# A change to a kernel

A Trainium2 kernel in Tile. Each change is traced through the code before it is run; then its result is given, and at the end why.

## The inputs

From the reference program:

~~~python
D_MODEL = 1024
BATCH = 1
SEQ = 1024
DEPTH = 1
MEM_LEN = 256
SSM_WIDTH = D_MODEL // 2
SSM_GROUP = 16
SSM_GROUPS = SSM_WIDTH // SSM_GROUP
SSM_STATE = 64
SSM_LOG_STEP_MIN = math.log(1e-3)
SSM_LOG_STEP_MAX = math.log(1e-1)
GLA_WIDTH = D_MODEL - SSM_WIDTH
GLA_HEADS = 4
GLA_DV = GLA_WIDTH // GLA_HEADS
GLA_DK = GLA_DV // 2
GLA_KEY_WIDTH = GLA_HEADS * GLA_DK
GLA_GATE_RANK = 16
GLA_TAU = 16.0
GLA_CHUNK = 16
MIX_WIDTH = SSM_WIDTH + GLA_WIDTH
IN_COLS = SSM_WIDTH + 2 * GLA_KEY_WIDTH + 2 * GLA_WIDTH + GLA_GATE_RANK
MEM_HEADS = 4
MEM_HEAD_DIM = D_MODEL // MEM_HEADS
D_FF = 4 * D_MODEL
DN_ALPHA = (2.0 * DEPTH) ** 0.25
DN_BETA = (8.0 * DEPTH) ** -0.25
LN_EPS = 1e-5
kernel_name = "hybrid_s5_gla_memxattn_deepnorm"
~~~

The reference program's inputs, by name, type and shape:

~~~text
x: float32 [1, 1024, 1024]
mem: float32 [1, 256, 1024]
emb_ln_g: float32 [1024]
emb_ln_b: float32 [1024]
mem_ln_g: float32 [1024]
mem_ln_b: float32 [1024]
w_in: float32 [1, 1024, 2064]
ssm_lam_re: float32 [1, 32, 64]
ssm_lam_im: float32 [1, 32, 64]
ssm_log_step: float32 [1, 32]
ssm_b_re: float32 [1, 32, 64, 16]
ssm_b_im: float32 [1, 32, 64, 16]
ssm_c_re: float32 [1, 32, 16, 64]
ssm_c_im: float32 [1, 32, 16, 64]
ssm_d: float32 [1, 32, 16]
w_glu: float32 [1, 512, 512]
b_glu: float32 [1, 512]
w_gate_up: float32 [1, 16, 256]
b_gate: float32 [1, 256]
gla_norm_g: float32 [1, 512]
w_out: float32 [1, 1024, 1024]
ln1_g: float32 [1, 1024]
ln1_b: float32 [1, 1024]
w_mq: float32 [1, 1024, 1024]
w_mkv: float32 [1, 1024, 2048]
w_mo: float32 [1, 1024, 1024]
ln2_g: float32 [1, 1024]
ln2_b: float32 [1, 1024]
w_ff1: float32 [1, 1024, 4096]
w_ff2: float32 [1, 4096, 1024]
ln3_g: float32 [1, 1024]
ln3_b: float32 [1, 1024]
~~~

## The kernel

This version passes the check below. Parts that the changes do not touch are left out, as marked.

~~~python
from contextlib import ExitStack, contextmanager
import concourse.bass as bass
import concourse.tile as tile
from concourse import mybir
from concourse._compat import with_exitstack
F32 = mybir.dt.float32
F32R = mybir.dt.float32r
I32 = mybir.dt.int32
U8 = mybir.dt.uint8
AF = mybir.ActivationFunctionType
ALU = mybir.AluOpType
AX = mybir.AxisListType
PSUM = bass.MemoryType.PSUM
DRAM = bass.MemoryType.DRAM
P = 128
D = 1024
SEQ = 1024
NT = SEQ // P
MEM = 256
NG = 32
NJ = NG // 2
SH = 16
T = 8
EPS = 1e-5
ALPHA = 2.0 ** 0.25
TAU = 16.0
LEVELS = (1, 2, 4, 8, 16, 32, 64)
MAGIC = 12582912.0
FP = 30
FA = 2.6
FB = 4
FT = 4
LIGHT = 191
MT = 64
ML = 15
GE = 2.6
GA = 8.0
MW = 3
MV0 = 3
MO0 = 2
MWR = 4
MWU = 7
MQK = 3
MVV = 11
MW1 = 3
MV1 = 3
MO1 = 3
MQ0 = 255
ON = 206
MWA = 15
LAGO = 3
MWS = 11
MW0 = 13
MD = 255
MU1 = 89
LEADU = 4
EDGE = 8
RE = 160
OE = 16
PP = 0
# ... lines 61 to 68 left out
TE = 1
CM = 255
GLN = 53
KE = 32
GD = (0,)
GB = 5.0
GC = 15
# ... lines 76 to 84 left out
):
    nc = tc.nc
    V = nc.vector
    A = nc.scalar
    G = nc.gpsimd
    PE = nc.tensor
# ... lines 91 to 93 left out
    NGRP = 16
    dram = ctx.enter_context(tc.tile_pool(name="dram", bufs=1, space=DRAM))
    h0_d = dram.tile([SEQ, D], F32, name="h0_d")
    u_d = dram.tile([512, T, P], F32, name="u_d")
    y_d = dram.tile([512, T, P], F32, name="y_d")
    gk_d = dram.tile([P, 2, SEQ], F32, name="gk_d")
    v_d = dram.tile([SEQ, 512], F32, name="v_d")
    sr_d = dram.tile([SEQ, 512], F32, name="sr_d")
    a_d = dram.tile([D, D], F32, name="a_d")
    vw_d = dram.tile([D, D], F32, name="vw_d")
    g_d = dram.tile([7, NGRP, P, 512], F32, name="g_d")
    p1_d = dram.tile([EDGE, P, 512], F32, name="p1_d")
    taps_d = dram.tile([NJ // 2, SH, 2, 2, 2 * P], F32, name="taps_d")
    const = ctx.enter_context(tc.tile_pool(name="const", bufs=1))
    small = ctx.enter_context(tc.tile_pool(name="small", bufs=4))
    rowp = ctx.enter_context(tc.tile_pool(name="rowp", bufs=1))
    rawp = ctx.enter_context(tc.tile_pool(name="rawp", bufs=4))
    wp = ctx.enter_context(tc.tile_pool(name="wp", bufs=5))
    arena = ctx.enter_context(tc.tile_pool(name="arena", bufs=9))
    stage = ctx.enter_context(tc.tile_pool(name="stage", bufs=2))
    psp = ctx.enter_context(tc.tile_pool(name="psp", bufs=2, space=PSUM))
    def slot(name, shape, dtype=F32):
        return arena.tile(shape, dtype, tag="s", name=name)
    def bank(tag="d", shape=(P, 512)):
        return psp.tile(list(shape), F32, tag=tag, bufs={"d": 3, "s": 3, "g": 2}[tag], name="ps_" + tag)
    def traced(e):
        return next(i for i in reversed(nc.cur_bb.bb.instructions) if i.engine == e.engine)
    @contextmanager
    def behind(*ins):
        with ExitStack() as z:
            for i in ins or (traced(V),):
                z.enter_context(tc.issue_after(i))
            yield
    def ts(e, o, i, s1, s2=None, op0=ALU.mult, op1=None):
        if s2 is None:
            e.tensor_scalar(out=o, in0=i, scalar1=s1, scalar2=None, op0=op0)
        else:
            e.tensor_scalar(out=o, in0=i, scalar1=s1, scalar2=s2, op0=op0, op1=op1)
    def tt(e, o, a, b, op):
        e.tensor_tensor(out=o, in0=a, in1=b, op=op)
    def stt(e, o, a, s, b, op0, op1):
        e.scalar_tensor_tensor(out=o, in0=a, scalar=s, in1=b, op0=op0, op1=op1)
    def act(o, i, f=AF.Copy, **kw):
        A.activation(out=o, in_=i, func=f, **kw)
    def split(hi, lo, src, scale=None, e=nc.vector):
        if scale is None:
            act(hi, src)
            tt(e, lo, src, hi.bitcast(F32), ALU.subtract)
        else:
            act(hi, src, scale=scale)
            stt(V, lo, src, scale, hi.bitcast(F32), ALU.mult, ALU.subtract)
    P3 = ((0, 0), (0, 1), (1, 0))
    def mm3(o, lhs, rhs, first, last, more=False):
        for n, (i, j) in enumerate(P3):
            PE.matmul(o, lhs(i), rhs(j), start=first and n == 0, stop=last and n == 2, skip_group_check=more)
    def rsqrt1(y, v, eps, t):
        vh, w = t[:, 0:1], t[:, 1:2]
        ts(V, vh, v, eps, -0.5, ALU.add, ALU.mult)
        ts(V, y.bitcast(I32), vh.bitcast(I32), -0.5, 1597463007.0 - 2.0 ** 30 - 2.0 ** 22, ALU.mult, ALU.add)
        for _ in range(3):
            stt(V, w, y, vh, y, ALU.mult, ALU.mult)
            stt(V, y, w, 1.5, y, ALU.add, ALU.mult)
    def rsqrt_n(y, v, eps, t):
        n = y.shape[1]
        vh, w = t[:, 0:n], t[:, n:2 * n]
        ts(V, vh, v, eps, -0.5, ALU.add, ALU.mult)
        ts(V, y.bitcast(I32), vh.bitcast(I32), -0.5, 1597463007.0 - 2.0 ** 30 - 2.0 ** 22, ALU.mult, ALU.add)
        for _ in range(3):
            tt(V, w, y, y, ALU.mult)
            tt(V, w, w, vh, ALU.mult)
            stt(V, y, w, 1.5, y, ALU.add, ALU.mult)
    ident = const.tile([P, P], F32, name="ident")
    G.memset(ident, 0.0)
    G.affine_select(out=ident, in_=ident, compare_op=ALU.not_equal, fill=1.0, base=0,
                    pattern=[[-1, P]], channel_multiplier=1)
    def eng(bits, i):
        return V if bits >> i & 1 else G
    def weight(src, shape, e=nc.vector, hl=None):
        raw = rawp.tile(shape, F32, tag="raw", name="raw")
        nc.sync.dma_start(out=raw, in_=src)
        if hl is None:
            hl = wp.tile([P, 2] + list(shape[1:]), F32R, tag="w", name="hl")
        split(hl[:, 0], hl[:, 1], raw, e=e)
        return hl
    def wcols(src, k0, c0, e=nc.vector, hl=None):
        return weight(src[k0 * P:(k0 + 2) * P, c0:c0 + 512].rearrange("(k p) n -> p k n", p=P), [P, 2, 512], e, hl)
    def ln_rows(g, b):
        r = rowp.tile([P, 2, D], F32, tag="row", name="row")
        for i, v in enumerate((g, b)):
            if len(v.shape) == 1:
                v = v.rearrange("(o n) -> o n", o=1)
            nc.sync.dma_start(out=r[:, i, :], in_=v.to_broadcast([P, D]))
        return r
    def norm_stats(xt, st=None):
        mv = small.tile([P, 2], F32, tag="mv", name="mv")
        tq = small.tile([P, 4], F32, tag="tq", name="tq")
        half_done = st is not None
        if not half_done:
            st = small.tile([P, 2, 6], F32, tag="st", name="st")
        for i in range(1 if half_done else 0, 2):
            V.bn_stats(out=st[:, i, :], in_=xt[:, i * 512:(i + 1) * 512])
        V.bn_aggr(out=mv, in_=st)
        rsqrt1(tq[:, 0:1], mv[:, 1:2], EPS, tq[:, 1:3])
        return mv, tq
    def layer_norm(xt, rows, light=False, st=None, alone=False):
        mv, tq = norm_stats(xt, st)
        lo_, hi_ = slice(0, 512), slice(512, D)
        if alone:
            stt(V, xt, xt, mv[:, 0:1], rows[:, 0, :], ALU.subtract, ALU.mult)
            stt(V, xt, xt, tq[:, 0:1], rows[:, 1, :], ALU.mult, ALU.add)
            return
        if light:
            stt(V, xt[:, lo_], xt[:, lo_], mv[:, 0:1], rows[:, 0, lo_], ALU.subtract, ALU.mult)
            stt(V, tq[:, 3:4], mv[:, 0:1], -1.0, tq[:, 0:1], ALU.mult, ALU.mult)
            act(xt[:, hi_], xt[:, hi_], AF.Identity, scale=tq[:, 0:1], bias=tq[:, 3:4])
            tt(G, xt[:, hi_], xt[:, hi_], rows[:, 0, hi_], ALU.mult)
        else:
            stt(V, xt, xt, mv[:, 0:1], rows[:, 0, :], ALU.subtract, ALU.mult)
            act(xt[:, hi_], xt[:, hi_], scale=tq[:, 0:1])
        stt(V, xt[:, lo_], xt[:, lo_], tq[:, 0:1], rows[:, 1, lo_], ALU.mult, ALU.add)
        tt(G, xt[:, hi_], xt[:, hi_], rows[:, 1, hi_], ALU.add)
    def transposes(src_ap, dst):
        for b in range(2):
            pt = bank("s", (P, 4, P))
            for j in range(4):
                PE.transpose(pt[:, j, :], src_ap(4 * b + j), ident)
            hi, lo = dst(b)
            split(hi, lo, pt)
    act(small.tile([P, 1], F32, tag="sm2", name="a0"), ident[:, 0:1], AF.Tanh)
    mrow = slot("mrow", [P, 4, D])
    mnT = slot("mnT", [P, 2, 8, MEM], F32R)
    prm_s = slot("prm", [P, 4096])
    gbr = mrow[0:16, 0, 0:P]
    gb = mrow[:, 0, P:P + 16]
    for mt in range(2):
        nc.sync.dma_start(out=mrow[:, 2 + mt, :], in_=mem[mt * P:(mt + 1) * P, :])
    for i, v in enumerate((mem_ln_g, mem_ln_b)):
        nc.scalar.dma_start(out=gbr[8 * i:8 * i + 8, :], in_=v.rearrange("(k p) -> k p", p=P))
    gps = bank("g")
# ... lines 233 to 237 left out
        mv, tq = norm_stats(xm)
# ... lines 239 to 254 left out
    lst = const.tile([P, 2], F32, name="lst")
# ... lines 256 to 259 left out
    G.tensor_copy(out=pm[64:80, :].rearrange("j (g p) -> j g p", g=2),
                  in_=lst[64:80, :].unsqueeze(2).to_broadcast([16, 2, 64]))
# ... lines 262 to 266 left out
    def h0(k, hl):
        return h0T[k // 4][hl][:, k % 4, :]
    class Filler:
        def __init__(self, *streams):
            self.streams = list(streams)
        def __iter__(self):
            for z in self.streams:
                yield from z
        def run(self, us=1e9):
            while us > 0 and self.streams:
                c = next(self.streams[0], None)
                if c is None:
                    self.streams.pop(0)
                else:
                    us -= c
    def alternate(*streams):
        streams = [(iter(z), n) for z, n in streams]
        while streams:
            for z in list(streams):
                for _ in range(z[1]):
                    c = next(z[0], None)
                    if c is None:
                        streams.remove(z)
                        break
                    yield c
    def mem_w(c0):
        bits = {0: MW, D: MV0}.get(c0, MV1 if c0 >= D else MW1)
        return [weight(w_mkv[kk * 512:(kk + 1) * 512, c0:c0 + 256].rearrange("(k p) n -> p k n", p=P), [P, 4, 256],
                       eng(bits, kk))
                for kk in range(2)]
    def mem_proj(ws):
        ps = bank("d", (P, 2, MEM))
        for dk in range(2):
            for k in range(8):
                mm3(ps[:, dk, :], lambda i: ws[k // 4][:, i, k % 4, dk * P:(dk + 1) * P],
                    lambda j: mnT[:, j, k, :], k == 0, k == 7)
            yield 2.6
        o = stage.tile([P, 2, 2, MEM], F32R, tag="kv", bufs=1, name="kvT")
        split(o[:, 0], o[:, 1], ps)
        return o
    def mem_load(h):
        ws = mem_w(h * 256)
        raws = []
        for ch in range(2):
            raw = rawp.tile([P, 4, 256], F32, tag="raw", name="wq")
            nc.sync.dma_start(out=raw, in_=w_mq[ch * 512:(ch + 1) * 512, h * 256:(h + 1) * 256]
                              .rearrange("(k p) n -> p k n", p=P))
            raws.append(raw)
        return ws, raws
    def mem_wqT(raw, tag):
        wq = wp.tile([P, 2, 2, 512], F32R, tag="w", name="wqT")
        for dk in range(2):
            ps = bank(tag, (P, 4, P))
            for ck in range(4):
                PE.transpose(ps[:, ck, :], raw[:, ck, dk * P:(dk + 1) * P], ident)
            split(wq[:, 0, dk, :], wq[:, 1, dk, :], ps.rearrange("p a c -> p (a c)"))
        return wq
    def mem_stream(heads, tag, room=None):
        nxt = mem_load(heads[0])
        yield 0
        for h in heads:
# ... lines 328 to 334 left out
            for r0 in range(0, D, 256):
# ... lines 336 to 341 left out
                st = stage.tile([P, 2, MEM], F32, tag="rt", bufs=3, name="ast")
# ... lines 343 to 352 left out
            for n in range(2):
                for mt in range(2):
# ... lines 355 to 359 left out
                    st = (prm_s[:, z:z + 512] if room is not None and z
                          else stage.tile([P, 512], F32, tag="rt", bufs=3, name="vst"))
# ... lines 362 to 365 left out
    def z_block(w, tok, t, epi):
        po = bank()
        for k in range(8):
            mm3(po, lambda i: tok(h0(k, i), t), lambda j: w[k // 2][:, j, k % 2, :], k == 0, k == 7)
        epi(t, po)
    def z_tm(w, tok, epi):
        for t in range(NT):
            z_block(w, tok, t, epi)
    def tok_block(ap, t):
        return ap[:, t * P:(t + 1) * P]
    def tok_stride(ap, t):
        return ap.rearrange("p (c t) -> p t c", t=T)[:, t, :]
    def load_x(tk):
        nc.sync.dma_start(out=xs[tk // 4][:, tk % 4, :], in_=x[tk * P:(tk + 1) * P, :])
# ... lines 380 to 382 left out
    for tk in range(4):
        load_x(tk)
    fill.run(F2)
    rows = ln_rows(emb_ln_g, emb_ln_b)
    fill.run(F3)
    h0T = [[slot(f"h0T{kh}{hl}", [P, 4, SEQ], F32R) for hl in range(2)] for kh in range(2)]
    fill.run()
    wr = [wcols(w_in, 2 * kp, 1536, eng(MWR, kp)) for kp in range(4)]
    xs.append(slot("xs1", [P, 4, D]))
    ng = prm_s[:, 2944:3456]
    nc.sync.dma_start(out=ng, in_=gla_norm_g.to_broadcast([P, 512]))
    act(ng, ng, scale=0.5)
    srs = []
    def r_epi(t, po):
        th_ = stage.tile([P, 512], F32, tag="rt", bufs=3, name="rt")
        act(th_, po, AF.Tanh, scale=0.5)
        if srs:
            srs.pop()()
        stt(V, th_, th_, 1.0, po, ALU.add, ALU.mult)
        tt(eng(RE, t), th_, th_, ng, ALU.mult)
        srs.append(lambda: nc.scalar.dma_start(out=sr_d[t * P:(t + 1) * P, :], in_=th_))
    def embed(tk):
        xt = xs[tk // 4][:, tk % 4, :]
        layer_norm(xt, rows, LIGHT >> tk & 1)
        transposes(lambda k: xt[:, k * P:(k + 1) * P],
                   lambda b: tuple(h0T[b][hl][:, :, tk * P:(tk + 1) * P] for hl in range(2)))
        nc.scalar.dma_start(out=h0_d[tk * P:(tk + 1) * P, :], in_=xt)
    bglu = const.tile([P, 4], F32, name="bglu")
    bgate = const.tile([P, 2], F32, name="bgate")
    for tk in range(3):
        embed(tk)
        load_x(tk + 4)
        if tk == PP:
            pps = bank("g")
            PE.transpose(pps[:, 0:P], pm, ident)
            act(prm_s[:, 0:96], pps[:, 0:96])
            act(bglu, pps[:, 96:100], scale=0.5)
            act(bgate, pps[:, 100:102])
            cps = bank("g", (P, 2, 4, 64))
            for ri in range(2):
                for i in range(4):
                    for g in range(2):
                        PE.matmul(cps[64 * g:64 * g + 64, ri, i, :], cn[:, ri, i, :],
                                  ident.rearrange("p (j g h) -> p g j h", g=2, h=SH)[:, g], start=True, stop=True)
            act(prm_s[:, 2432:2944], cps.rearrange("p r i n -> p (r i n)"))
        if tk:
            z_block(wr, tok_block, tk - 1, r_epi)
    scr = prm_s[:, 0:1024].rearrange("p (a j) -> p a j", j=NJ)
    scr_n = [0]
    def pt(n=1):
        i = scr_n[0]
        scr_n[0] += n
        return scr[:, i, :] if n == 1 else scr[:, i:i + n, :]
    e = V
    prm = pt(6)
    lr, li, ls = prm[:, 0, :], prm[:, 2, :], prm[:, 4, :]
    cst = prm_s[:, 2432:2944]
    for tk in range(3, NT):
        embed(tk)
# ... lines 442 to 450 left out
    wg = stage.tile([P, 8, 32], F32R, tag="cn", bufs=1, name="wg")
# ... lines 452 to 464 left out
    def gate(th, a):
        po = bank("s")
        PE.matmul(po, wup[a], glr[th], start=True, stop=True)
        t1, t2 = (stage.tile([P, 512], F32, tag="rt", bufs=3, name="gst") for _ in range(2))
        act(t1, po, AF.Abs, bias=bgate[:, a:a + 1])
        act(t1, t1, AF.Exp, scale=-1.0)
        act(t1, t1, AF.Ln, bias=1.0)
        ts(V, t2, po, bgate[:, a:a + 1], 0.0, ALU.add, ALU.min)
        tt(V, t2, t2, t1, ALU.subtract)
        nc.sync.dma_start(out=gk_d[:, a, th * 512:(th + 1) * 512], in_=t2)
    gates = [(th, a) for th in range(2) for a in range(2)]
    par = rowp.tile([P, 2352], F32, tag="row", name="par")
    par_n = [0]
    def keep(*dims):
        n = 1
        for d in dims:
            n *= d
        o = par_n[0]
        par_n[0] += n
        names = "abcd"[:len(dims)]
        return par[:, o:o + n].rearrange("p (" + " ".join(names) + ") -> p " + " ".join(names),
                                         **dict(zip(names, dims)))
# ... lines 487 to 496 left out
    def exp_parts(z):
# ... lines 498 to 501 left out
        ts(e, n, n, MAGIC, op0=ALU.subtract)
# ... lines 503 to 512 left out
        return ex, ex1
    def cmul(e, o_re, o_im, a_re, a_im, b_re, b_im, t):
        tt(e, o_re, a_re, b_re, ALU.mult)
        tt(e, t, a_im, b_im, ALU.mult)
        tt(e, o_re, o_re, t, ALU.subtract)
        tt(e, o_im, a_re, b_im, ALU.mult)
        tt(e, t, a_im, b_re, ALU.mult)
        tt(e, o_im, o_im, t, ALU.add)
# ... lines 521 to 524 left out
    mag, mag1 = exp_parts(zre)
    kk, hh, x2, sn, cm1, cs = (pt() for _ in range(6))
    ts(e, kk, zim, 0.15915494309189535, MAGIC, ALU.mult, ALU.add)
    ts(e, kk, kk, MAGIC, op0=ALU.subtract)
    src = zim
    for c in (6.28125, 0.0019350051879882812, 3.0199159819e-07):
        stt(e, hh, kk, -c, src, ALU.mult, ALU.add)
        src = hh
    ts(e, hh, hh, 0.5)
    tt(e, x2, hh, hh, ALU.mult)
    f = [1.0]
    for i in range(1, 18):
        f.append(f[-1] * i)
    ts(e, sn, x2, -1.0 / f[15])
    for i, sg in ((13, 1), (11, -1), (9, 1), (7, -1), (5, 1), (3, -1)):
        stt(e, sn, sn, sg / f[i], x2, ALU.add, ALU.mult)
    stt(e, sn, sn, 1.0, hh, ALU.add, ALU.mult)
    ts(e, cs, x2, 1.0 / f[16])
    for i, sg in ((14, -1), (12, 1), (10, -1), (8, 1), (6, -1), (4, 1), (2, -1)):
        stt(e, cs, cs, sg / f[i], x2, ALU.add, ALU.mult)
    ts(e, cs, cs, 1.0, op0=ALU.add)
    stt(e, cm1, sn, -2.0, sn, ALU.mult, ALU.mult)
    stt(e, sn, sn, 2.0, cs, ALU.mult, ALU.mult)
    ts(e, cs, cm1, 1.0, op0=ALU.add)
    pw = keep(2, 9, NJ)
    tw = pt(4)
    G.memset(pw[:, 0, 0, :], 1.0)
    G.memset(pw[:, 1, 0, :], 0.0)
    tt(e, pw[:, 0, 1, :], mag, cs, ALU.mult)
    tt(e, pw[:, 1, 1, :], mag, sn, ALU.mult)
    n = 1
    while n < 8:
        bc = [pw[:, r, n, :].unsqueeze(1).to_broadcast([P, n, NJ]) for r in range(2)]
        cmul(e, pw[:, 0, n + 1:2 * n + 1, :], pw[:, 1, n + 1:2 * n + 1, :],
             pw[:, 0, 1:n + 1, :], pw[:, 1, 1:n + 1, :], bc[0], bc[1], tw[:, 0:n, :])
        n *= 2
    m8 = keep(NJ)
    tt(e, m8, mag, mag, ALU.mult)
    tt(e, m8, m8, m8, ALU.mult)
    tt(e, m8, m8, m8, ALU.mult)
    pr, pi_ = cs, sn
    for i in range(3):
        o = (pt(), pt())
        cmul(e, o[0], o[1], pr, pi_, pr, pi_, tw[:, 0, :])
        pr, pi_ = o
    E0 = keep(2, 16, NJ)
    E1 = keep(2, 8, NJ)
    te = pt(8)
    for Et, cnt in ((E0, 16), (E1, 8)):
        G.memset(Et[:, 0, 0, :], 1.0)
        G.memset(Et[:, 1, 0, :], 0.0)
        n = 1
        while n < cnt:
            bc = [z.unsqueeze(1).to_broadcast([P, n, NJ]) for z in (pr, pi_)]
            cmul(e, Et[:, 0, n:2 * n, :], Et[:, 1, n:2 * n, :], Et[:, 0, 0:n, :], Et[:, 1, 0:n, :],
                 bc[0], bc[1], te[:, 0:n, :])
            o = (pt(), pt())
            cmul(e, o[0], o[1], pr, pi_, pr, pi_, tw[:, 0, :])
            pr, pi_ = o
            n *= 2
    order = ExitStack()
    order.enter_context(behind(split_u))
    nre, den, fre, fim = (pt() for _ in range(4))
    tt(e, nre, mag1, cs, ALU.mult)
    tt(e, nre, nre, cm1, ALU.add)
    tt(e, den, lr, lr, ALU.mult)
    tt(e, fre, li, li, ALU.mult)
    tt(e, den, den, fre, ALU.add)
    V.reciprocal(den, den)
    aim = pw[:, 1, 1, :]
    tt(e, fre, nre, lr, ALU.mult)
    tt(e, hh, aim, li, ALU.mult)
    tt(e, fre, fre, hh, ALU.add)
    tt(e, fre, fre, den, ALU.mult)
    tt(e, fim, aim, lr, ALU.mult)
    tt(e, hh, nre, li, ALU.mult)
    tt(e, fim, fim, hh, ALU.subtract)
    tt(e, fim, fim, den, ALU.mult)
    Bb = keep(2, NJ, SH)
    b2 = prm_s[:, 1024:1792].rearrange("p (r j h) -> p r j h", r=3, j=NJ)
    for ri, b in enumerate((ssm_b_re, ssm_b_im)):
        nc.sync.dma_start(out=b2[:, ri], in_=b[0].rearrange("(j g) p h -> (g p) j h", g=2))
    cmul(G, Bb[:, 0], Bb[:, 1], b2[:, 0], b2[:, 1], fre.unsqueeze(2).to_broadcast([P, NJ, SH]),
         fim.unsqueeze(2).to_broadcast([P, NJ, SH]), b2[:, 2])
    mask = const.tile([P, 5, 64], U8, name="mask")
    mk = prm_s[:, 0:5 * P].rearrange("p (a t) -> p a t", a=5)
    ii, jj, xf, gt, ge = (mk[:, i, :] for i in range(5))
    ii, jj = ii.bitcast(I32), jj.bitcast(I32)
    G.iota(ii, pattern=[[1, P]], base=0, channel_multiplier=0)
    G.iota(jj, pattern=[[0, P]], base=0, channel_multiplier=1)
    tt(V, gt, ii, jj, ALU.is_gt)
    tt(V, ii, ii, jj, ALU.bitwise_xor)
    tt(V, xf, ii, gt, ALU.mult)
    def right(ap, s, two):
        return ap.rearrange("p (n w s) -> p n w s", w=2, s=s)[:, :, two, :]
    for li, s in enumerate(LEVELS[:5]):
        ts(V, ge, xf, float(s), op0=ALU.is_ge)
        stt(V, mask[:, li, :].rearrange("p (n s) -> p n s", s=s), right(xf, s, 1), float(2 * s),
            right(ge, s, 1), ALU.is_lt, ALU.mult)
    NB = 2
    class Batch:
        def __init__(self, bt):
            self.bt = bt
            sa = slot("s5", [P, 4096])
            def region(o, pat, **kw):
                n = 1
                for v in kw.values():
                    n *= v
                return sa[:, o:o + n].rearrange(pat, **kw)
            self.uT = region(0, "p (g c) -> p g c", g=2 * NB, c=P)
            self.Mt = region(512, "p (g j n) -> p g j n", j=NB, g=2, n=P)
            self.Wt = region(1024, "p (r j n) -> p r j n", r=2, j=NB, n=P)
            self.wtmp = region(1536, "p (r j n) -> p r j n", r=2, j=NB, n=P)
            self.S = region(1024, "p (r j c) -> p r j c", r=2, j=NB, c=P)
            self.rot = region(2048, "p (r j c) -> p r j c", r=2, j=NB, c=P)
            self.rs = region(2560, "p (r j c) -> p r j c", r=2, j=NB, c=P)
            self.Vt = region(3072, "p (r j t h) -> p r j t h", r=2, j=NB, t=9, h=SH)
            self.tmp = region(3648, "p (j c) -> p j c", j=NB, c=P)
            self.tmp9 = region(0, "p (r j t h) -> p r j t h", r=2, j=NB, t=9, h=SH)
    rows2 = [slice(0, 64), slice(64, 128)]
    def s5_t0(b):
        j0 = b.bt * NB
        js = slice(j0, j0 + NB)
        def outer(e, o, w, a, m, shape, signs):
            shape = [P] + shape
            for r in range(2):
                for q in range(2):
                    tt(e, (o, w)[r][:, q], a(q ^ r).to_broadcast(shape), m(r).to_broadcast(shape), ALU.mult)
            for q in range(2):
                if signs[q]:
                    tt(e, o[:, q], o[:, q], w[:, q], signs[q])
                else:
                    stt(e, o[:, q], o[:, q], -1.0, w[:, q], ALU.mult, ALU.subtract)
        outer(V, b.Vt, b.tmp9, lambda q: C2[:, q, js, :].unsqueeze(2),
              lambda r: pw[:, r, :, js].rearrange("p t j -> p j t").unsqueeze(3), [NB, 9, SH], (ALU.subtract, None))
        w_, t_ = (z.rearrange("p r j (t h) -> p r j t h", t=T) for z in (b.wtmp, b.rs))
        outer(V, w_, t_, lambda q: Bb[:, q, js, :].unsqueeze(2),
              lambda r: pw[:, r, 0:8, js].rearrange("p t j -> p j t")[:, :, ::-1].unsqueeze(3), [NB, T, SH],
              (ALU.subtract, ALU.add))
        w_, t_ = (z.rearrange("p r j (a b) -> p r j a b", a=8) for z in (b.rot, b.S))
        outer(eng(CM, b.bt), w_, t_, lambda q: E0[:, q, :, js].rearrange("p a j -> p j a").unsqueeze(2),
              lambda r: E1[:, r, :, js].rearrange("p a j -> p j a").unsqueeze(3), [NB, 8, 16], (ALU.subtract, ALU.add))
    def s5_t1(b):
        wps = bank("g", (P, 2 * NB, P))
        for r in range(2):
            for j in range(NB):
                PE.transpose(wps[:, r * NB + j, :], b.wtmp[:, r, j, :], ident)
        act(b.Wt.rearrange("p r j n -> p (r j n)"), wps.rearrange("p a n -> p (a n)"))
    def s5_t2(b):
        j0 = b.bt * NB
        taps = b.rs.rearrange("p r j c -> p (r j c)").rearrange("p (j n) -> p j n", j=NB)
        G.memset(taps[0:80, :, 0:P], 0.0)
        tps = [bank("g", (P, NB, P)) for _ in range(2)]
        prs = [slice(64 * gl, 64 * gl + SH) for gl in range(2)]
        for j in range(NB):
            for r in range(2):
# ... lines 681 to 683 left out
        for pr_, z in zip(prs, tps):
            act(taps[pr_, :, P + SH:2 * P], z[pr_, :, SH:P])
            tt(V, taps[pr_, :, P:P + SH], z[pr_, :, 0:SH], ED[pr_, j0:j0 + NB], ALU.add)
        td = taps_d[b.bt]
        for gl in range(2):
            nc.sync.dma_start(out=td[:, gl], in_=taps[64 * gl:64 * gl + SH])
# ... lines 690 to 692 left out
    def s5_m1(b):
        for g in range(2 * NB):
            r0 = (2 * b.bt * NB + g) * SH
            nc.sync.dma_start(out=b.uT[:, g, :], in_=u_d[r0:r0 + SH].rearrange("h t c -> t h c"))
    def s5_m2(b):
        js = slice(b.bt * NB, b.bt * NB + NB)
        rs, rot, tmp, S_, w_ = b.rs, b.rot, b.tmp, b.S, b.wtmp
# ... lines 700 to 718 left out
        tt(V, S_[:, :, :, 1:P], rs[:, :, :, 0:P - 1], ro[0], ALU.mult)
        tt(V, w_[:, :, :, 1:P], rs[:, ::-1, :, 0:P - 1], ro[1], ALU.mult)
        for r in range(2):
            tt(V, S_[:, r, :, 1:P], S_[:, r, :, 1:P], w_[:, r, :, 1:P], (ALU.subtract, ALU.add)[r])
    def s5_m3(b):
        gl1 = b.rs.rearrange("p r j c -> p (r j) c").rearrange("p (j g) c -> p j g c", g=2)
        ys = [bank("s", (P, NB, P)) for _ in range(2)]
        for j in range(NB):
            for gl in range(2):
                PE.matmul(ys[gl][:, j, :], b.Mt[:, gl, j, :], b.uT[:, 2 * j + gl, :], start=True, stop=False)
            for r in range(2):
                for gl in range(2):
                    PE.matmul(ys[gl][:, j, :], b.Vt[rows2[gl], r, j, 1:9, :].rearrange("p t h -> p (t h)"),
                              b.S[rows2[gl], r, j, :], start=False, stop=r == 1)
        for gl, yps in enumerate(ys):
            y_ = gl1[:, :, gl, :]
            act(y_, yps, AF.Square, scale=0.21145921592587034)
            stt(V, y_, y_, 1.0, yps, ALU.add, ALU.mult)
            act(y_, y_, AF.Tanh, scale=0.7978845608028654)
            stt(V, y_, y_, 1.0, yps, ALU.add, ALU.mult)
        gl1 = gl1.rearrange("p j g c -> p (j g) c")
        for g in range(2 * NB):
            r0 = (2 * b.bt * NB + g) * SH
            nc.sync.dma_start(out=y_d[r0:r0 + SH].rearrange("h t c -> t h c"), in_=gl1[:, g, :])
    NBT = NJ // NB
    bat = {}
    def s5(stage_, i):
        if i < NBT:
            if stage_ is s5_t0:
                bat[i] = Batch(i)
            stage_(bat[i])
    s5(s5_t0, 0)
    order.close()
    qk = slot("qk", [P, 4, SEQ])
    G.memset(qk[:, 0, 0:1], 0.0)
    def z_fm(w, fo, th):
        po = bank()
        for k in range(8):
            mm3(po, lambda i: w[k // 2][:, i, k % 2, fo * P:(fo + 1) * P],
                lambda j: h0(k, j)[:, th * 512:(th + 1) * 512], k == 0, k == 7)
        return po
    wgl = []
    def z_stream():
        wqk = []
        for fo in range(4):
            us = stage.tile([P, T, P], F32, tag="kv", bufs=1, name="us")
# ... lines 765 to 782 left out
        for t in range(NT):
# ... lines 784 to 788 left out
            vs = stage.tile([P, 512], F32, tag="rt", bufs=3, name="vs")
# ... lines 790 to 831 left out
    dcl = const.tile([P, 2, NT], F32, name="dcl")
    G.tensor_copy(out=dcl, in_=dc[P])
# ... lines 834 to 838 left out
        def __init__(self, name):
            self.t, self.name = {}, name
        def __call__(self, kh, th):
            if (kh, th) not in self.t:
                self.t[kh, th] = slot(f"{self.name}{kh}{th}", [P, 2, 4, 512], F32R)
            return self.t[kh, th]
        def lhs(self, k, i, t):
            return self(k // 4, t // 4)[:, i, k % 4, (t % 4) * P:(t % 4 + 1) * P]
        def rhs(self, k, j, th):
            return self(k // 4, th)[:, j, k % 4, :]
        def dst(self, t):
            return lambda b: tuple(self(b, t // 4)[:, hl, :, (t % 4) * P:(t % 4 + 1) * P] for hl in range(2))
    ya = Act("y")
    def y_split(th, k):
        hi, lo = (ya(0, th)[:, i, k, :].rearrange("p (c t) -> p c t", t=T) for i in range(2))
        with behind(traced(V), traced(A)):
            split(hi, lo, Y0[:, k, :].rearrange("p (t c) -> p c t", t=T)[:, th * 64:(th + 1) * 64, :], scale=0.25)
    R = []
    def res(t):
        return R[t // 4][:, t % 4, :]
    def load_res(th):
        R.append(slot(f"R{th}", [P, 4, D]))
        for t in range(4 * th, 4 * th + 4):
            nc.sync.dma_start(out=res(t), in_=h0_d[t * P:(t + 1) * P, :])
    ys = []
    def next_y():
        if ys:
            y_split(*ys.pop(0))
# ... lines 867 to 905 left out
    Q = g2.rearrange("p (a h t) -> p a h t", a=2, h=2)
    K = qk[:, 2:4, :]
    Am = g3.rearrange("p (c h t) -> p c h t", c=8, h=4)
    S = stage.tile([P, 2, P], F32, tag="cn", bufs=1, name="S")
# ... lines 910 to 912 left out
    hrow = [slice(0, 64), slice(64, 128)]
    def pick(ap, s, two):
        return ap.rearrange("p a (n w s) -> p a n w s", w=2, s=s)[:, :, :, two, :]
    def scores(c, s, po):
        for a in range(2):
            xr = Q[:, a, :, c * P:(c + 1) * P].rearrange("p h (n w s) -> p h n w s", w=2, s=s)[:, :, :, 1, :]
            PE.matmul(po[:, 2 * a:2 * a + 2], K[:, a, c * P:(c + 1) * P], xr, start=True, stop=True)
    prod = y1f[:, 0:2048].rearrange("p (a t) -> p a t", a=2)
    ones2 = const.tile([P, 4], F32, name="ones2")
# ... lines 922 to 926 left out
    def diagonal(hb):
# ... lines 928 to 937 left out
        dg = small.tile([P, 16], F32, tag="dg", bufs=2, name="dg")
        V.tensor_copy(dg, po.rearrange("p c a h -> p (c a h)"))
        tt((G, V)[hb], Am[:, 4 * hb:4 * hb + 4].rearrange("p c h t -> p (c h) t"),
           ident.unsqueeze(1).to_broadcast([P, 16, P]), dg.unsqueeze(2).to_broadcast([P, 16, P]), ALU.mult)
    def level(hb, li, s):
        if s == 64:
            ps = bank("g", (P, 2, 4, 64))
# ... lines 945 to 976 left out
    for li, s in enumerate(LEVELS):
# ... lines 978 to 983 left out
    def gla_load(tk):
        nc.sync.dma_start(out=v_[tk % 2], in_=v_d[tk * P:(tk + 1) * P, :])
        nc.sync.dma_start(out=sr_[tk % 2], in_=sr_d[tk * P:(tk + 1) * P, :])
    def gla_keys(tk):
        kp_ = bank("s", (P, 2, P))
        for a in range(2):
            PE.transpose(kp_[:, a, :], K[:, a, tk * P:(tk + 1) * P], ident)
        act(K[:, :, tk * P:(tk + 1) * P], kp_)
    def gla_chunk(tk):
# ... lines 993 to 1009 left out
        sq = small.tile([P, 12], F32, tag="sq", name="sq")
# ... lines 1011 to 1026 left out
    def gla_out(tk):
        yp = bank("s", (P, 4, P))
        for h in range(4):
            PE.transpose(yp[:, h, :], Am[:, tk, h, :], ident)
        split(*ya.dst(tk)(1), yp)
    late = []
    def flush(keep=0):
        while len(late) > keep:
            late.pop(0)()
    def block(a, w, ks, n, t, epi, lag):
        po = bank()
        for k in ks:
            mm3(po, lambda i: a.lhs(k, i, t), lambda j: w[(k - ks[0]) // 2][:, j, k % 2, :], k == ks[0], k == ks[-1])
        flush(lag - 1)
        epi(n, t, po)
    def dense(a, wsrc, epi, lag, room=(), ahead=None):
        for n in range(2):
            w = [wcols(wsrc, 2 * kp, n * 512, eng(MD, 4 * n + kp), room[kp] if n == 0 and kp < len(room) else None)
                 for kp in range(4)]
            if n and ahead:
                ahead()
            for t in range(NT):
                block(a, w, range(8), n, t, epi, lag)
    def post_norm(put, rows, scale=ALPHA, ahead=False):
        half = stage.tile([P, NT, 2, 6], F32, tag="cn", bufs=1, name="half") if ahead else None
# ... lines 1052 to 1071 left out
    for tk in range(NT + 2):
# ... lines 1073 to 1088 left out
    def softmax_epi(n, t, po):
        sm = small.tile([P, 3, 2], F32, tag="sm", name="sm")
        V.reduce_max(out=sm[:, 0, :], in_=po.rearrange("p (h m) -> p h m", h=2), axis=AX.X)
        ts(V, sm[:, 0, :], sm[:, 0, :], -1.0 / 16.0)
        pr_ = stage.tile([P, 2, MEM], F32, tag="rt", bufs=3, name="prob")
# ... lines 1094 to 1098 left out
        def tail():
            pt_ = bank("s", (P, 4, P))
            for b in range(4):
                PE.transpose(pt_[:, b, :], pr_[:, b // 2, (b % 2) * P:(b % 2 + 1) * P], ident)
            hi, lo = pa.dst(t)(n)
            split(hi, lo, pt_)
# ... lines 1105 to 1108 left out
    def xpart(n):
        if n not in xp:
            xp[n] = slot("x" + n, [P, 2, 4, 512], F32R)
        return xp[n]
    def x_cut(n, m, src, e=nc.vector):
        split(xpart(n)[:, 0, :, m * P:(m + 1) * P], xpart(n)[:, 1, :, m * P:(m + 1) * P], src, e=e)
    def x_tile(t):
# ... lines 1116 to 1118 left out
        def turn(src):
            pt = bank("s", (P, 4, P))
            for j in range(4):
                PE.transpose(pt[:, j, :], src[:, j * P:(j + 1) * P], ident)
            return pt
# ... lines 1124 to 1127 left out
        d1, d3, d2 = (stage.tile([P, 512], F32, tag="rt", bufs=3, name="xd") for _ in range(3))
# ... lines 1129 to 1141 left out
    UP = (("a11", "b11", "g", True), ("a12", "b21", "g", False), ("s1", "t1", "s", True), ("s3", "t3", "d", False),
# ... lines 1143 to 1149 left out
    def w1_load(j):
        if j in w1r or j >= len(segs):
            return
        (g, ks), w1r[j] = segs[j], {}
        if len(ks) == 5:
            nc.sync.dma_start(out=pr1[:, g % 4], in_=p1_d[g])
        for f_ in range(1 if len(ks) == 2 else 2):
            raw = rawp.tile([P, 8, P], F32, tag="raw", name="raw")
            nc.sync.dma_start(out=raw, in_=w_ff1[:, (2 * g + f_) * P:(2 * g + f_ + 1) * P].rearrange("(k p) n -> p k n", p=P))
            for kh in range(2):
                w1r[j]["a%d%d" % (f_ + 1, kh + 1)] = raw[:, 4 * kh:4 * kh + 4, :].rearrange("p k n -> p (k n)")
# ... lines 1161 to 1175 left out
    def up_first():
        z = wp.tile([P, 2, 2, 512], F32R, tag="w", name="w1q")
        upq.extend(z[:, i] for i in range(2))
        w1_load(0)
        w1_load(1)
        for u in ups[:2]:
            w1_prep(*u)
    dense(pa, vw_d, post_norm(lambda t: x_tile(t) if t < 4 else None, ln_rows(ln2_g, ln2_b), ahead=True), LAG3, ahead=up_first)
    flush()
    for _ in range(2):
        z = wp.tile([P, 2, 2, 512], F32R, tag="w", name="w1q")
        upq += [z[:, i] for i in range(2)]
    wr_, hb_ = (wp.tile([P, 4, 512], F32, tag="w", name=n) for n in ("w1s", "hid"))
    hk_ = stage.tile([P, 2, 512], F32, tag="kv", bufs=1, name="hid")
    pr1 = rowp.tile([P, 4, 512], F32, tag="row", name="pr")
# ... lines 1191 to 1193 left out
    def hid_block():
        nblk[0] += 1
        return blocks[(nblk[0] - 1) % len(blocks)]
    DOWN = ("a11", "a12", "s4", "s1", "s2", "s3", "a22")
    hid = {}
    def hid_store(g, n):
        nc.sync.dma_start(out=g_d[DOWN.index(n), g], in_=hid[g][n])
    def relu2(o, i):
        act(o, i, AF.Relu)
        act(o, o, AF.Square)
# ... lines 1204 to 1255 left out
    NP = NGRP // 2
    NS = 7 * NP
# ... lines 1258 to 1261 left out
    def half(n, gp):
        return res_b[n][gp // 4][:, 2 * (gp % 4):2 * (gp % 4) + 2, :]
    def resident(n, gp):
        if gp % 4 == 0:
            res_b[n].append(slot(n, [P, 8, 512]))
        f_, c = {"t": (0, 0), "b12": (0, 1), "b22": (1, 1)}[n]
        nc.sync.dma_start(out=half(n, gp), in_=w2[f_][:, 2 * gp:2 * gp + 2, c * 512:(c + 1) * 512])
    def down_load(s):
        k, gp = divmod(s, NP)
        ar[s] = rawp.tile([P, 2, 512], F32, tag="raw", name="ha")
# ... lines 1272 to 1276 left out
        if k in (1, 4):
            b21[s] = rawp.tile([P, 2, 512], F32, tag="raw", name="b21")
# ... lines 1279 to 1281 left out
    def halves(hi, lo, src, e=nc.vector):
        act(hi, src)
        tt(e, lo, src, hi.bitcast(F32), ALU.subtract)
# ... lines 1285 to 1292 left out
        t_, b12, b22 = (lambda n=n: half(n, gp) for n in ("t", "b12", "b22"))
# ... lines 1294 to 1308 left out
    def quarter(q, m):
        return res(4 * q[0] + m)[:, q[1] * 512:(q[1] + 1) * 512]
# ... lines 1311 to 1332 left out
    def stats(t, n, nw=512):
        if t not in sts:
            sts[t] = small.tile([P, D // nw, 6], F32, tag="st" if nw == 512 else "st4", name="st")
        for i in range(512 // nw):
            j = n * 512 // nw + i
            V.bn_stats(out=sts[t][:, j, :], in_=res(t)[:, j * nw:(j + 1) * nw])
    def last_stats(ts_):
        n = len(ts_)
        mv = small.tile([P, 16], F32, tag="dg", bufs=2, name="mvn")[:, 0:8].rearrange("p (t c) -> p t c", c=2)
        tq = small.tile([P, 12], F32, tag="sq", name="tqn")
# ... lines 1343 to 1354 left out
    def last_norm(t, mean, rstd):
        for n in range(2):
            c = slice(n * 512, (n + 1) * 512)
            r, g_, b_ = res(t)[:, c], rows3[:, 0, c], rows3[:, 1, c]
            stt(V, r, r, mean, g_, ALU.subtract, ALU.mult)
            if t == NT - 1:
                stt(V, r, r, rstd, b_, ALU.mult, ALU.add)
            else:
                act(r, r, scale=rstd)
                tt(G, r, r, b_, ALU.add)
            nc.sync.dma_start(out=out[t * P:(t + 1) * P, c], in_=r)
    first = []
    def half_stats(m):
        with behind():
            for n in range(2):
                stats(m, n)
            if m == 3:
                first.extend(last_stats(range(4)))
    def norm_half():
        with behind():
            last_norm(*first.pop(0))
    nl, npr = [0], [0]
    def down_ahead(load, prep):
        while nl[0] < min(load, NS):
            down_load(nl[0])
            nl[0] += 1
        while npr[0] < min(prep, NS):
            down_prep(npr[0])
            npr[0] += 1
    edge_cells = []
    def more_cells(n):
        z = slot("cell", [P, 2, 2, 2, 512], F32R)
        more = [z[:, i] for i in range(n)]
        cells.extend(more)
        return more
    def down_first():
        more_cells(2)
        edge_cells.extend(more_cells(2))
        down_ahead(2, 2)
    nw_ = 2
    for i, (j, g, k) in enumerate(ups):
# ... lines 1396 to 1399 left out
        if i == 2 * EDGE:
            blocks += [stage.tile([P, 512], F32, tag="rt", bufs=3, name="hid") for _ in range(3)]
# ... lines 1402 to 1406 left out
    for _ in range(5):
        cells.append(wp.tile([P, 2, 2, 512], F32R, tag="w", name="cell"))
    us_ = [stage.tile([P, 512], F32, tag="rt", bufs=3, name="u") for _ in range(3)]
    us_.append(stage.tile([P, 512], F32, tag="kv", bufs=1, name="u"))
    rows3 = ln_rows(ln3_g, ln3_b)
    def steps(s, banks):
        k, gp = divmod(s, NP)
        a = ac[s]
        for g in range(2):
            b = (bc_[s] if k < 6 else last_b[gp // 2][:, gp % 2])[:, :, g]
            for m, c, w, po in banks:
                mm3(po, lambda i: a[:, i, g, m * P:(m + 1) * P], lambda j: b[:, j, c:c + w],
                    gp == 0 and g == 0, gp == NP - 1 and g == 1)
# ... lines 1420 to 1435 left out
    def last_half(m):
        nw = 256 if m == 3 else 512
        stats(4 + m, 1, nw)
# ... lines 1439 to 1457 left out
_INS = ['x', 'mem', 'emb_ln_g', 'emb_ln_b', 'mem_ln_g', 'mem_ln_b', 'w_in', 'ssm_lam_re', 'ssm_lam_im',
# ... lines 1459 to 1461 left out
_OUTS = [((1, 1024, 1024), 'float32')]
def kernel(**inputs):
# ... lines 1464 to 1470 left out
    for name in _INS:
# ... lines 1472 to 1475 left out
        args.append(nc.dram_tensor(f"in_{name}_dram", a.shape, _mybir.dt.from_np(a.dtype), kind="ExternalInput").ap())
    for i, (shape, dtype) in enumerate(_OUTS):
        dt = _mybir.dt.from_np(_np.dtype(dtype))
        args.append(nc.dram_tensor(f"out_{i}_dram", shape, dt, kind="ExternalOutput").ap())
# ... lines 1480 to 1485 left out
~~~

## The check

Each version is built for the chip and then run in the instruction-level simulator with its race detector on. The run must end, and the outputs must be finite and agree with the reference within bounds. A version can fail by a data race, a semaphore race, a deadlock, NaN or inf, wrong values, a read of memory that it has not written, or a refusal by the build. The simulator fills memory that was never written with NaN and refuses most reads of bytes that still belong to an earlier tile. Tile gives a tile its slot at its first write; tiles of one tag take their slots in the order in which the code first writes them, while other ready work may be reordered; a deadlock over slots is found when the kernel is built.

## Change 1, to the kernel above

~~~diff
--- before.py
+++ after.py
@@ -30,16 +30,17 @@
 FA = 2.6
 FB = 4
 FT = 4
-LIGHT = 191
+LIGHT = 0
+AST = 248
 MT = 64
 ML = 15
 GE = 2.6
 GA = 8.0
 MW = 3
 MV0 = 3
-MO0 = 2
-MWR = 4
-MWU = 7
+MO0 = 3
+MWR = 15
+MWU = 15
 MQK = 3
 MVV = 11
 MW1 = 3
@@ -195,8 +196,20 @@
         V.bn_aggr(out=mv, in_=st)
         rsqrt1(tq[:, 0:1], mv[:, 1:2], EPS, tq[:, 1:3])
         return mv, tq
-    def layer_norm(xt, rows, light=False, st=None, alone=False):
-        mv, tq = norm_stats(xt, st)
+    def norm_stats_a(xt):
+        mv = small.tile([P, 2], F32, tag="mv", name="mv")
+        tq = small.tile([P, 4], F32, tag="tq", name="tq")
+        act(xt, xt, accum_out=tq[:, 1:2])
+        ts(V, mv[:, 0:1], tq[:, 1:2], 1.0 / D)
+        ts(V, tq[:, 3:4], tq[:, 1:2], -1.0 / D)
+        for i in range(2):
+            act(bank("g"), xt[:, i * 512:(i + 1) * 512], AF.Square, bias=tq[:, 3:4], accum_out=(tq[:, 2:3], tq[:, 0:1])[i])
+        tt(V, mv[:, 1:2], tq[:, 2:3], tq[:, 0:1], ALU.add)
+        ts(V, mv[:, 1:2], mv[:, 1:2], 1.0 / D)
+        rsqrt1(tq[:, 0:1], mv[:, 1:2], EPS, tq[:, 1:3])
+        return mv, tq
+    def layer_norm(xt, rows, light=False, st=None, alone=False, by_act=False):
+        mv, tq = norm_stats_a(xt) if by_act else norm_stats(xt, st)
         lo_, hi_ = slice(0, 512), slice(512, D)
         if alone:
             stt(V, xt, xt, mv[:, 0:1], rows[:, 0, :], ALU.subtract, ALU.mult)
@@ -403,7 +416,7 @@
         srs.append(lambda: nc.scalar.dma_start(out=sr_d[t * P:(t + 1) * P, :], in_=th_))
     def embed(tk):
         xt = xs[tk // 4][:, tk % 4, :]
-        layer_norm(xt, rows, LIGHT >> tk & 1)
+        layer_norm(xt, rows, LIGHT >> tk & 1, by_act=AST >> tk & 1)
         transposes(lambda k: xt[:, k * P:(k + 1) * P],
                    lambda b: tuple(h0T[b][hl][:, :, tk * P:(tk + 1) * P] for hl in range(2)))
         nc.scalar.dma_start(out=h0_d[tk * P:(tk + 1) * P, :], in_=xt)
@@ -558,30 +571,6 @@
         cmul(e, pw[:, 0, n + 1:2 * n + 1, :], pw[:, 1, n + 1:2 * n + 1, :],
              pw[:, 0, 1:n + 1, :], pw[:, 1, 1:n + 1, :], bc[0], bc[1], tw[:, 0:n, :])
         n *= 2
-    m8 = keep(NJ)
-    tt(e, m8, mag, mag, ALU.mult)
-    tt(e, m8, m8, m8, ALU.mult)
-    tt(e, m8, m8, m8, ALU.mult)
-    pr, pi_ = cs, sn
-    for i in range(3):
-        o = (pt(), pt())
-        cmul(e, o[0], o[1], pr, pi_, pr, pi_, tw[:, 0, :])
-        pr, pi_ = o
-    E0 = keep(2, 16, NJ)
-    E1 = keep(2, 8, NJ)
-    te = pt(8)
-    for Et, cnt in ((E0, 16), (E1, 8)):
-        G.memset(Et[:, 0, 0, :], 1.0)
-        G.memset(Et[:, 1, 0, :], 0.0)
-        n = 1
-        while n < cnt:
-            bc = [z.unsqueeze(1).to_broadcast([P, n, NJ]) for z in (pr, pi_)]
-            cmul(e, Et[:, 0, n:2 * n, :], Et[:, 1, n:2 * n, :], Et[:, 0, 0:n, :], Et[:, 1, 0:n, :],
-                 bc[0], bc[1], te[:, 0:n, :])
-            o = (pt(), pt())
-            cmul(e, o[0], o[1], pr, pi_, pr, pi_, tw[:, 0, :])
-            pr, pi_ = o
-            n *= 2
     order = ExitStack()
     order.enter_context(behind(split_u))
     nre, den, fre, fim = (pt() for _ in range(4))
@@ -639,29 +628,34 @@
             self.rot = region(2048, "p (r j c) -> p r j c", r=2, j=NB, c=P)
             self.rs = region(2560, "p (r j c) -> p r j c", r=2, j=NB, c=P)
             self.Vt = region(3072, "p (r j t h) -> p r j t h", r=2, j=NB, t=9, h=SH)
+            self.rt = region(512, "p (r j c) -> p r j c", r=2, j=NB, c=P)
             self.tmp = region(3648, "p (j c) -> p j c", j=NB, c=P)
             self.tmp9 = region(0, "p (r j t h) -> p r j t h", r=2, j=NB, t=9, h=SH)
     rows2 = [slice(0, 64), slice(64, 128)]
+    def outer(e, o, w, a, m, shape, signs):
+        shape = [P] + shape
+        for r in range(2):
+            for q in range(2):
+                tt(e, (o, w)[r][:, q], a(q ^ r).to_broadcast(shape), m(r).to_broadcast(shape), ALU.mult)
+        for q in range(2):
+            if signs[q]:
+                tt(e, o[:, q], o[:, q], w[:, q], signs[q])
+            else:
+                stt(e, o[:, q], o[:, q], -1.0, w[:, q], ALU.mult, ALU.subtract)
     def s5_t0(b):
         j0 = b.bt * NB
         js = slice(j0, j0 + NB)
-        def outer(e, o, w, a, m, shape, signs):
-            shape = [P] + shape
-            for r in range(2):
-                for q in range(2):
-                    tt(e, (o, w)[r][:, q], a(q ^ r).to_broadcast(shape), m(r).to_broadcast(shape), ALU.mult)
-            for q in range(2):
-                if signs[q]:
-                    tt(e, o[:, q], o[:, q], w[:, q], signs[q])
-                else:
-                    stt(e, o[:, q], o[:, q], -1.0, w[:, q], ALU.mult, ALU.subtract)
         outer(V, b.Vt, b.tmp9, lambda q: C2[:, q, js, :].unsqueeze(2),
               lambda r: pw[:, r, :, js].rearrange("p t j -> p j t").unsqueeze(3), [NB, 9, SH], (ALU.subtract, None))
         w_, t_ = (z.rearrange("p r j (t h) -> p r j t h", t=T) for z in (b.wtmp, b.rs))
         outer(V, w_, t_, lambda q: Bb[:, q, js, :].unsqueeze(2),
               lambda r: pw[:, r, 0:8, js].rearrange("p t j -> p j t")[:, :, ::-1].unsqueeze(3), [NB, T, SH],
               (ALU.subtract, ALU.add))
-        w_, t_ = (z.rearrange("p r j (a b) -> p r j a b", a=8) for z in (b.rot, b.S))
+        if b.bt:
+            s5_r0(b)
+    def s5_r0(b):
+        js = slice(b.bt * NB, b.bt * NB + NB)
+        w_, t_ = (z.rearrange("p r j (a b) -> p r j a b", a=8) for z in (b.rot, b.rt))
         outer(eng(CM, b.bt), w_, t_, lambda q: E0[:, q, :, js].rearrange("p a j -> p j a").unsqueeze(2),
               lambda r: E1[:, r, :, js].rearrange("p a j -> p j a").unsqueeze(3), [NB, 8, 16], (ALU.subtract, ALU.add))
     def s5_t1(b):
@@ -748,6 +742,31 @@
                 bat[i] = Batch(i)
             stage_(bat[i])
     s5(s5_t0, 0)
+    m8 = keep(NJ)
+    tt(e, m8, mag, mag, ALU.mult)
+    tt(e, m8, m8, m8, ALU.mult)
+    tt(e, m8, m8, m8, ALU.mult)
+    pr, pi_ = cs, sn
+    for i in range(3):
+        o = (pt(), pt())
+        cmul(e, o[0], o[1], pr, pi_, pr, pi_, tw[:, 0, :])
+        pr, pi_ = o
+    E0 = keep(2, 16, NJ)
+    E1 = keep(2, 8, NJ)
+    te = pt(8)
+    for Et, cnt in ((E0, 16), (E1, 8)):
+        G.memset(Et[:, 0, 0, :], 1.0)
+        G.memset(Et[:, 1, 0, :], 0.0)
+        n = 1
+        while n < cnt:
+            bc = [z.unsqueeze(1).to_broadcast([P, n, NJ]) for z in (pr, pi_)]
+            cmul(e, Et[:, 0, n:2 * n, :], Et[:, 1, n:2 * n, :], Et[:, 0, 0:n, :], Et[:, 1, 0:n, :],
+                 bc[0], bc[1], te[:, 0:n, :])
+            o = (pt(), pt())
+            cmul(e, o[0], o[1], pr, pi_, pr, pi_, tw[:, 0, :])
+            pr, pi_ = o
+            n *= 2
+    s5_r0(bat[0])
     order.close()
     qk = slot("qk", [P, 4, SEQ])
     G.memset(qk[:, 0, 0:1], 0.0)
~~~

### Trace

1. The diff in order.
- Constants: `LIGHT` 191 to 0, `AST = 248` is new, and `MO0`, `MWR`, `MWU` get more V bits.
- `norm_stats_a`: columns of `mv` and `tq`, two writes to tag "g" banks, and accumulator outputs. `layer_norm` gains `by_act`.
- `embed` passes `by_act=AST >> tk & 1`.
- The block `m8`, `pr, pi_`, `E0`, `E1`, `te` is removed from before `order`.
- `Batch` gains `rt` at columns 512:1024 of the "s" slot. `outer` is hoisted. The rotation table leaves `s5_t0` for `s5_r0`, with `b.rt` replacing `b.S`.
- The removed block returns after `s5(s5_t0, 0)`, followed by `s5_r0(bat[0])`.

2. Engine bits. `eng(MWR, kp)` for kp 0..3 with 15 gives V four times; it was G, G, V, G with 4. The lo half is a `tensor_tensor` on SBUF operands, legal on VectorE. `MWU` and `MO0` are used in unprinted lines, but can only choose V or G there. Closed.

3. `norm_stats_a`, columns. 248 = 0b11111000, so tiles 3..7 use it and tiles 0..2 keep `bn_stats`. `act(xt, xt, accum_out=tq[:, 1:2])` copies in place and sums 1024 elements. `mv[:, 0:1]` becomes the mean and `tq[:, 3:4]` the negative mean. The two Square calls accumulate into `tq[:, 2:3]` and `tq[:, 0:1]`. Is an accumulator overwritten before it is read? `tt(V, mv[:, 1:2], tq[:, 2:3], tq[:, 0:1], ALU.add)` reads both before `rsqrt1` writes `tq[:, 0:1]` and `tq[:, 1:3]`. The value sum((x-mean)^2)/D is the variance. `LIGHT` is 0, so the light path that reuses `tq[:, 3:4]` is not entered. The arithmetic holds.

4. `norm_stats_a`, banks. `bank("g")` is [128, 512] F32, one 2 KiB bank. ScalarE writes 4-byte elements, which the Trainium skill permits in its PSUM page. Nobody reads the bank; Tile orders its reuse against the two slots of "g". No earlier holder has to wait for a later one: `pps` and `cps` are created and evacuated at tk == 0. No deadlock is visible.

5. `outer` and `rt`. For `bt` 0, `s5_t0` now skips the rotation table, and `s5_r0(bat[0])` runs once `E0` and `E1` are bound. For `bt` >= 1, `s5_r0` is called inside. Does `rt` at 512:1024 collide? `tmp9` covers 0:576 (2*2*9*16), and its last read is in the first `outer`, before `rt` is written. `Mt` covers 512:1024 too; its load belongs to `s5_t2`, partly left out, and the printed scratch use is finished inside `s5_r0`. `uT` covers 0:512, `rot` 2048:2560, `rs` 2560:3072, all disjoint from `rt`. Size 2*2*128 = 512 matches. Closed by the column arithmetic.

6. The moved block, inputs. It reads `mag`, `cs`, `sn`, `tw` and new `pt()` slots. `kk, hh, x2, sn, cm1, cs = (pt() for _ in range(6))` places `sn` and `cs` in `scr`, which is `prm_s[:, 0:1024]`, 16 columns per slot, 64 slots. What is written to `prm_s` between the old place and the new one?
   - `nre, den, fre, fim` take fresh slots.
   - `b2` is `prm_s[:, 1024:1792]`, outside `scr`.
   - `mk = prm_s[:, 0:5 * P]` is columns 0:640, which is slots 0..39.

7. Which slots hold `sn` and `cs`? Let h be the slots taken in left-out lines before `kk`. Visible takes: `prm` 6, the six above, `tw` 4, three rounds of 2 (6), `te` 8, seven doubling rounds of 2 (4 for `E0`, 3 for `E1`) 14, and the last four. The sum is 48 + h, and it must fit 64 slots if the counter only grows, so h <= 16. Then `sn` is slot 9 + h <= 25 and `cs` slot 11 + h <= 27: columns ending at 448 or lower. Both lie inside 0:640 for every possible h. Even a counter reset in a hidden line would only have to leave them below slot 40. `mag` comes from `exp_parts`, whose allocation is left out, so its place is not claimed.

8. Who writes those columns before the moved reads? `G.iota(ii, ...)` fills 0:128, `G.iota(jj, ...)` 128:256, `tt(V, gt, ii, jj, ALU.is_gt)` 384:512, `tt(V, xf, ii, gt, ALU.mult)` 256:384, and `ts(V, ge, xf, ...)` 512:640. All 128 partitions are written. In the earlier order the phase powers were complete before these writes. Now `pr, pi_ = cs, sn` and the first `cmul` come afterwards in program order. Could Tile hoist the moved reads? They follow the overwrites in the trace, so its dependency tracking makes them wait. There is no race; the read gets mask data on every schedule.

9. Is it an illegal read of another tile? `prm_s` is one tile and its bytes are written, so G does not apply. The contents are merely the wrong ones.

10. The size of the result. Unit phase is lost. Slots 16..23 are `xf`, values from 0 to 127. Slots 24..31 are `gt`, values 0 or 1. Slots 8..15 are `jj`, integer bits that read as nearly zero floats. Example h = 16: `sn` in slot 25 is `gt` columns 16:32, and `cs` in slot 27 is `gt` columns 48:64. On partitions 0..15 both equal 1. Three squarings give (1+i)^8 = 16; four more in the `E0` rounds give 2^64. The next squaring, in the `E1` loop, gives 2^128, beyond fp32: inf. The following `cmul` multiplies inf by 0: NaN. With `xf` values, 127^8 is about 6.8e16 and overflow comes sooner. Only when both land in `jj` (h <= 4) do the phases collapse to near zero and perhaps stay finite.

11. Which is likelier? The hidden lines must produce `zre`, `zim`, the step exponential and the `exp_parts` temporaries `n`, `ex`, `ex1`; more than four slots is probable. `E0` and `E1` feed `rot`, used by the scan, whose output `S` is contracted over partitions in `s5_m3`, so an inf or NaN spreads to `y_d`.

12. Remaining places. `Bb` now precedes `m8`, `E0`, `E1` in `keep`; the total in `par` is unchanged. `te` and the new `o` slots overwrite mask scratch only after `mask` was produced, ordered by tracked accesses. `b2` is untouched. `order` now also spans the moved V instructions, an added edge behind `split_u`, which is already traced.

13. Weighing. The normalisation change and `rt` close. The certain fault is that `cs` and `sn` are read after the mask scratch at `prm_s[:, 0:640]` replaced them. The expected first sign is overflow in the repeated squarings, giving inf or NaN; finite wrong values remain the alternative if the slots fell in the iota region.

Verdict before the run: it produces NaN or inf (chance of passing: 3 in 100).

### Result

The version produced NaN or inf.

~~~text
NonfiniteError: par_1114 has 1392 nonfinite elements, 33.984375%
~~~

## Trying a fix

Step 8 found it: `par_1114` is the tile `par`, holding `E0` and `E1`. 1392 at 33.984375% means 4096 elements, 128 partitions by 32: a two-row doubling slice would fit. The repair must keep `scr` intact until the moved reads; `b2`'s region is already dead.

~~~diff
--- before.py
+++ after.py
@@ -597,5 +597,5 @@
          fim.unsqueeze(2).to_broadcast([P, NJ, SH]), b2[:, 2])
     mask = const.tile([P, 5, 64], U8, name="mask")
-    mk = prm_s[:, 0:5 * P].rearrange("p (a t) -> p a t", a=5)
+    mk = prm_s[:, 1024:1024 + 5 * P].rearrange("p (a t) -> p a t", a=5)
     ii, jj, xf, gt, ge = (mk[:, i, :] for i in range(5))
     ii, jj = ii.bitcast(I32), jj.bitcast(I32)
~~~

The mask scratch now takes columns 1024:1664, inside `b2`'s 1024:1792. The loads and the `cmul` for `Bb` have already overwritten and read that region, and Tile orders the new writes behind them. `cs`, `sn` and `tw`, and likely `mag`, then survive in `scr` until the moved block. The space total is unchanged. The remaining risk is a second fault further on, in the accumulator statistics or in `rt`, that the NaN hid; it looks small. Chance of passing: 88 in 100.

The patched version passed the check.

The run confirms that moving the mask scratch out of `scr` cures the fault; the patched version was not run on a chip. `E0`, `E1`, `by_act` and `rt` all stay as change 1 set them. The mask writes now wait for the last use of `b2`; the `iota` calls already followed that `cmul` in the order of the code, where both are GpSimd work. "Likely `mag`" rested on left-out lines. The code allows another repair: to write the mask block after the moved block.

## Why change 1 failed

The rule comes from the code: two views of `prm_s` share bytes, and a slice of `scr` keeps its value only until a write through any view covers it. Dependency tracking keeps the order as written and does not save the old value. In the original kernel the power tables stood before the mask, so `cs` and `sn` had been read by then. The overwritten operands are wrong by the program itself, so a chip would compute garbage too (not run).

The trace in hindsight. The forecast was right. Steps 6 to 8 decided it, and they hold: with a counter that only grows, the slot arithmetic puts `sn` and `cs` under the mask scratch for every possible number of hidden slots. Step 10's h = 16 example overflows only in the `E1` loop; `xf` values can overflow in the `E0` loop already. Both loops make an access of the reported size, so the size alone does not say which one overflowed. Step 11 rested on left-out lines when it guessed more than four hidden slots; the nonfinite result makes the near-zero case of step 10 unlikely. Its spread to `y_d` was not reached. The patched version keeps the `by_act` and `rt` changes, which supports steps 3 to 5 in the simulator.

To carry over. When a block is moved later, list each scratch slice it reads and check every write in between to the same bytes of the parent tile, under whatever view's name, here `pt()` slots against `mk` in `prm_s`.
